# A change to a kernel

A Trainium2 kernel in raw Bass. Each change is traced through the code before it is run; then its result is given, and at the end why.

## The inputs

From the reference program:

~~~python
D_MODEL = 1024
BATCH = 1
SEQ = 256
DEPTH = 2
HEAD_DIM_ATTN = 64
N_HEADS_SB = 8
N_HEADS_DIL = 8
WIDTH_SB = N_HEADS_SB * HEAD_DIM_ATTN
WIDTH_DIL = N_HEADS_DIL * HEAD_DIM_ATTN
ATTN_WIDTH = WIDTH_SB + WIDTH_DIL
DIL_CONFIGS = ((128, 1), (512, 4), (2048, 16))
Q_BLOCK = 128
NUM_BUCKETS = 32
MAX_DISTANCE = 2048
N_HEADS_MLSTM = 8
HEAD_DIM_MLSTM = D_MODEL // N_HEADS_MLSTM
MLSTM_WIDTH = N_HEADS_MLSTM * HEAD_DIM_MLSTM
MLSTM_CHUNK = 128
CONV_WIDTH = 4
FORGET_BIAS_LO = 3.0
FORGET_BIAS_HI = 6.0
D_FF = 2816
N_EVEN = (DEPTH + 1) // 2
N_ODD = DEPTH // 2
EPS = 1e-6
N_EVEN_2 = (DEPTH + 1) // 2
N_ODD_2 = DEPTH // 2
HEAD_DIM = 64
NEG = -1e30
BIG = 1e30
NORM_EPS = 1e-6
N_BUCKETS = 32
MAX_DISTANCE_2 = 1024
N_BIAS_HEADS = 8
NSA_HEADS = 8
NSA_KV_HEADS = 2
NSA_GROUP = NSA_HEADS // NSA_KV_HEADS
CMP_LEN = 32
CMP_STRIDE = 16
CMP_HIDDEN = 256
SLC_BLOCK = 64
SLC_TOPN = 16
NSA_WINDOW = 512
NSA_QBLOCK = 128
MOBA_HEADS = 8
MOBA_BLOCK = 256
MOBA_TOPK = 3
MLA_HEADS = 4
def setup_inputs(seed=0):
    out = dict(first_inputs(seed))
    for name, value in second_inputs(seed + 1).items():
        if name != "x":
            out[name + "_2"] = value
    return out
def setup_inputs(seed=0):
    import zlib
    import numpy as np
    out = dict(_drawn_inputs(seed))
    spreads = {}
    factors = {'mlstm_head_g': 3.473,
     'rel_table_2': 3.129,
     'final_norm_2': 8.362,
     'norm_mix_2': 8.0,
     'norm_ffn_2': 3.498,
     'nsa_pos_k_2': 8.0,
     'nsa_pos_v_2': 8.0,
     'nsa_ck_w1_2': 4.53,
     'nsa_ck_w2_2': 5.074,
     'mla_q_norm_2': 8.0,
     'mla_kv_norm_2': 8.0,
     'mla_w_q_up_2': 3.111,
     'swa_sinks_2': 46.57}
    for name, (base, spread) in spreads.items():
        noise = np.random.default_rng([zlib.crc32(name.encode()), seed]).standard_normal(out[name].shape)
        drawn = base * np.exp(spread * noise) if base else spread * noise
        out[name] = jnp.asarray(drawn.astype(out[name].dtype))
    for name, factor in factors.items():
        out[name] = (out[name] * factor).astype(out[name].dtype)
    return out
~~~

## The kernel

This version passes the check below. Parts that the changes do not touch are left out, as marked.

~~~python
import math
from contextlib import ExitStack
import numpy as np
import concourse.bass as bass
from concourse import mybir
F32 = mybir.dt.float32
F32R = mybir.dt.float32r
ALU = mybir.AluOpType
ACT = mybir.ActivationFunctionType
AX = mybir.AxisListType
P = 128
T = 256
TT = T // P
D = 1024
KT = D // P
DH = 64
H = 8
# ... lines 18 to 20 left out
FE = 512
EC = FE // 256
W3 = 3 * P
NCMP = 15
NEG = -1e30
# ... lines 26 to 28 left out
GAINBUFS = 4
# ... lines 30 to 37 left out
    scaled = np.log(np.maximum(d, 1).astype(np.float32) / np.float32(16)) / np.float32(math.log(max_distance / 16))
    log_part = 16 + (scaled * np.float32(16)).astype(np.int32)
    return np.where(d < 16, d, np.minimum(log_part, 31))
C_IDENT = 0
# ... lines 42 to 50 left out
C_EPS = C_LOWER + 16
# ... lines 52 to 58 stand in the diff
    c[:, C_IDENT:C_IDENT + P] = np.eye(P)
    c[:, C_MSTRICT:C_MSTRICT + P] = (j > p)[:, :P]
    for at, mask in ((C_STICK, np.where(j > p, 0, NEG)), (C_MINCL, j >= p)):
# ... lines 62 to 67 left out
    inv = np.float32(10000.0) ** (-np.arange(0, 64, 2, dtype=np.float32) / np.float32(64))
# ... lines 69 to 71 left out
    a = np.arange(4)
# ... lines 73 to 78 stand in the diff
    count = (d <= 128) * 1 + (d % 4 == 0) * 1 + (d % 16 == 0) * 1
# ... lines 80 to 83 left out
    rows = np.zeros((32, 5, W3), np.float32)
# ... lines 85 to 92 left out
def spread(ap, axis, n):
    dims = [list(x) for x in ap.ap]
    return bass.AP(ap.tensor, ap.offset, dims[:axis] + [[0, n]] + dims[axis:])
def build(nc, I, out):
    ctx = ExitStack()
    with ctx:
        def sb(name, shape, dt=F32):
# ... lines 100 to 109 left out
        nrm = sb("nrm", [P, TT, D])
        xh = sb("xh", [P, KT, T], F32R)
        xl = sb("xl", [P, KT, T], F32R)
        const = sb("const", [P, NCONST])
# ... lines 114 to 116 left out
        biasT = sb("biasT", [P, H, W3])
        big_addr = -(-nc.sbuf_base // 32) * 32
        big = sb("big", [P, 8192])
# ... lines 120 to 126 left out
        small = sb("small", [P, 512])
        aux = sb("aux", [P, 1664])
# ... lines 129 to 132 left out
        psum = ctx.enter_context(nc.psum_tensor("psum", [P, 8, 512], F32))
# ... lines 134 to 144 left out
        piece_used = sem("piece_used")
# ... lines 146 to 155 left out
        bias_in = sem("bias_in")
# ... lines 157 to 177 left out
        zeroed = sem("keys_padded")
# ... lines 179 to 182 left out
        scaled = sem("outputs_scaled")
# ... lines 184 to 192 left out
        comp_pe, comp_act, comp_dve = trio("compress")
        cmp_pe, cmp_act, cmp_dve = trio("cmp")
# ... lines 195 to 208 left out
        ident = const[:, C_IDENT:C_IDENT + P]
        def cols(w, c0, n):
            return w[:, c0:c0 + n].rearrange("(k p) n -> p k n", p=P)
        def slot(n, shape):
            k, w = shape
            return ring[n % RING][:, 0:k * w].rearrange("p (k w) -> p k w", k=k)
# ... lines 215 to 233 left out
        GU, DN, GUM = (KT, 256), (2, D), (KT // 2, FE)
# ... lines 235 to 263 left out
        wide_flat = wide[:, :, :, :].rearrange("p a h w -> p (a h w)")
# ... lines 265 to 267 left out
        S_NMX, S_SUM, S_INV = 88, 104, 120
        S_G = 136
        S_COL, S_THR, S_DEN = 184, 200, 216
        S_MG = 136
# ... lines 272 to 277 stand in the diff
        pad_b = [bias_flat[0:8, W3 + 512 * i:W3 + 512 * (i + 1)] for i in range(2)]
# ... lines 279 to 285 left out
        M_PRE, M_V = 0, 4096
# ... lines 287 to 293 stand in the diff
            return big[:, at:at + TT * w].rearrange("p (t w) -> p t w", t=TT)
        def big_t(at, m):
            return big[:, at + m * T:at + (m + 1) * T]
        def t2(at, scale=1.0):
            return [("TT", 0, 256, big[:, at:at + 512], scale)]
        def zpad(tile, pairs, scale=1.0):
            return ("Z", 0, pairs * P, tile, scale)
        def n1(dst, c=0, scale=1.0):
            return ("N", c, dst.shape[2], dst, scale)
# ... lines 303 to 309 left out
        def gview(at):
            return small[:, at:at + 48].rearrange("p (t w) -> p t w", t=TT)
        PROJ = {
# ... lines 313 to 321 left out
            "even": [qgroup(0, N_Q, 0.125), qgroup(1, N_Q, 0.125),
# ... lines 323 to 329 stand in the diff
            "odd": [[n1(big_n(O_CQ, 256))], [n1(big_n(O_CKV, P)), n1(big_n(O_KR, 64), P)],
# ... lines 331 to 333 left out
        PROJ_AT, at = {}, 0
# ... lines 335 to 343 left out
        def pair_heads(qat, keys):
            def products(p, t):
                q, n = big[:, qat + p * T + t * P:qat + p * T + (t + 1) * P], (t + 1) * P
                return [(0, 2 * n, q, padded(keys, p)[:, :, 0:n], True, True)]
            return products
# ... lines 349 to 353 left out
        def mla_heads(p, t):
            got, n = [], (t + 1) * P
            for i, h in enumerate(next_to(p)):
                qrT = aux[0:64, A_QRT + h * T + t * P:A_QRT + h * T + (t + 1) * P]
                got.append((i * n, i * n + n, big_t(O_QNT, h)[:, t * P:(t + 1) * P], big_t(O_KNT, h)[:, 0:n], True, False))
# ... lines 359 to 377 stand in the diff
                            lambda h, t: big_n(O_V, P)[:, t, 64 * (h // 4):64 * (h // 4) + 64],
                            H, 64, 512, pad=S_PAD + 32),
        }
        PADDED = [name for name in SOFT if SOFT[name]["pad"] is not None]
        at, steps = 0, 0
        for i, spec in enumerate(SOFT.values()):
# ... lines 384 to 389 stand in the diff
        stream = []
        def add(name, *args, gains=0, pieces=()):
            STAGES.append((name, args, gains))
            stream.extend(pieces)
# ... lines 394 to 420 left out
        for layer in range(2):
            add("norm", "ada", gains=3)
# ... lines 423 to 432 stand in the diff
                add("latent", pieces=[("one", cols(I["mla_w_q_up_2"][0], 0, 768), (2, 768)),
# ... lines 434 to 442 left out
        seen, INSTANCE = {}, []
        for name, _, _ in STAGES:
            INSTANCE.append(seen.get(name, 0))
            seen[name] = INSTANCE[-1] + 1
        GAINS = []
# ... lines 448 to 466 left out
        def boundary(eng, s):
# ... lines 468 to 473 stand in the diff
        @block.sync
        def _(sp):
            def load(n, src, shape):
                if n >= RING:
                    sp.wait_ge(piece_used, n - RING + 1)
                sp.dma_start(slot(n, shape), src).then_inc(loaded[n % RING], 16)
# ... lines 480 to 509 left out
        def _(pool):
# ... lines 511 to 577 left out
            for s, (name, args, used) in enumerate(STAGES):
                if name == "setup":
# ... lines 580 to 583 left out
                    for i in range(3):
                        pool.dma_start(rowbuf[i], spread(onerow[i], 1, P)).then_inc(rows_out, 16)
# ... lines 586 to 588 left out
                if name == "project":
                    for tile in {"attn": (big[:, QA:QA + 2048], big[:, KD:KD + 2048]),
# ... lines 591 to 596 stand in the diff
                    small_in(aux[0:64, 16:144], I["mlstm_conv_w"][0].rearrange("j (t p) -> (j t) p", p=P))
# ... lines 598 to 617 left out
                for _ in range(used):
                    if g < len(GAINS):
# ... lines 620 to 634 stand in the diff
        def early(s):
# ... lines 636 to 648 left out
                eng.wait_ge(tile_done, ran(s, "residual") + 1)
# ... lines 650 to 674 left out
        R_LOC, R_SLOTW, R_AFF = 800, 808, 900
# ... lines 676 to 689 left out
        hid = nrm[:, :, :].rearrange("p t (h w) -> p t h w", h=H)
# ... lines 691 to 698 stand in the diff
            def mm(out_, lhsT, rhs, start, stop, **kw):
                return pe.matmul(out_, lhsT, rhs, start=start, stop=stop, **kw)
            def piece_in(n):
                pe.wait_ge(loaded[n % RING], slot_count(n))
            def used(last, n):
                last.then_inc(piece_used, 1)
                pe.wait_ge(piece_used, n + 1)
                pe.nop().then_inc(split, 1)
# ... lines 707 to 827 left out
            def stick(s, k):
# ... lines 829 to 852 left out
                pe.wait_ge(zeroed, 4)
# ... lines 854 to 860 left out
            def soft_attention(s, k, names):
                run = pairs_of(names)
# ... lines 863 to 869 stand in the diff
                def scores_read(name, p):
                    pe.wait_ge(biased, SOFT[name]["step0"] + SOFT[name]["steps"] * p + 2)
# ... lines 872 to 881 left out
                def values(name, p, side):
# ... lines 883 to 885 left out
                    if p == 0 and side == 0:
                        pe.wait_ge(scaled, 2 * a["index"])
                    pt, c = PT[side], slice(h * a["dv"], (h + 1) * a["dv"])
# ... lines 889 to 903 stand in the diff
                pe.wait_ge(extra_in, EXTRA["mlstm"])
# ... lines 905 to 951 left out
            def residual(s, k, kind, coef):
                if k == 0:
# ... lines 954 to 1014 stand in the diff
# ... lines 1015 to 1091 left out
            def moe(s, k, layer):
# ... lines 1093 to 1209 left out
                give_back(3)
# ... lines 1211 to 1218 stand in the diff
                    fns[name](s, INSTANCE[s], *args)
                boundary(pe, s + 1)
        @block.scalar
        def _(act):
            steps = [0]
            def link(ins):
                steps[0] += 1
                ins.then_inc(act_step, 1)
                act.wait_ge(act_step, steps[0])
            def high_part(n, shape):
                act.wait_ge(loaded[n % RING], slot_count(n))
                if n >= PARTS:
                    act.wait_ge(piece_used, n - PARTS + 1)
                w = shape[0] * shape[1]
                act.activation(wh[n % PARTS][:, 0:w], ring[n % RING][:, 0:w], ACT.Copy).then_inc(high, 1)
# ... lines 1234 to 1346 left out
            def project(s, k, name):
                widths = WIDTHS[name]
                act.wait_ge(ada_out, 16 * {"attn": 3, "mlstm": 9}.get(name, 12))
                for j, pieces in enumerate(PROJ[name]):
# ... lines 1351 to 1354 left out
                    for kind, c, m, dst, scale in pieces:
# ... lines 1356 to 1365 left out
                        elif kind == "Z":
                            n = m // P
                            both_ = dst.rearrange("p (j h t) -> p j h t", j=n, h=2)
                            src = psum[:, b, at:at + n * T].rearrange("p (j t) -> p j t", j=n)
                            act.activation(both_[0:64, :, 0, :], src[0:64], ACT.Copy, scale=scale)
                            dst, src = both_[64:P, :, 1, :], src[64:P]
                            at += n * T
                        else:
                            dst = dst.rearrange("p (i o t) -> p i o t", i=2, o=2)
# ... lines 1375 to 1381 stand in the diff
                    high_part(PIECE0[s] + j, GU)
                early_highs(s)
            def residual(s, k, kind, coef):
# ... lines 1385 to 1410 left out
            def soft_attention(s, k, names):
                run = pairs_of(names)
                for i, (name, p) in enumerate(run):
# ... lines 1414 to 1421 left out
                    act.wait_ge(p_turned, 2 * j + 1)
# ... lines 1423 to 1434 stand in the diff
                link(act.activation(aux[0:8, A_L:A_L + T], aux[0:8, A_L:A_L + T], ACT.Exp, scale=-1.0))
# ... lines 1436 to 1445 left out
            def mlstm(s, k):
                def outputs(h):
                    act.wait_ge(ml_pe, 3 * h + 5 if h < H - 1 else 3 * H)
                    act.activation(raw[:, :, h, :], psum[:, 4 + h % 2, 0:2 * VW].rearrange("p (t w) -> p t w", t=TT),
                                   ACT.Copy).then_inc(ml_act, 1)
                for h in range(H):
                    act.wait_ge(ml_dve, 4 * h + 2)
                    act.activation(mE[h % 2], mE[h % 2], ACT.Exp, scale=-1.0).then_inc(ml_act, 1)
                    if h >= 1:
# ... lines 1455 to 1475 stand in the diff
                                   accum_out=stat[:, t:t + 1])
# ... lines 1477 to 1482 left out
                act.wait_ge(piece_used, n + 1)
# ... lines 1484 to 1497 left out
            def router(s, k):
                for t in range(TT):
                    act.activation(rows_h[:, t, :], nrm[:, t, :], ACT.Copy).then_inc(rows_high, 1)
                act.wait_ge(route_pe, 3 * k + 1)
                act.activation(route[0:E, R_AFF:R_AFF + T], psum[0:E, 0, 0:T], ACT.Sigmoid).then_inc(route_act, 1)
                act.activation(stat[:, 7:8], const[:, C_EPS:C_EPS + 1], ACT.Silu)
            def final(s, k):
                norm(s, k, None)
# ... lines 1506 to 1513 stand in the diff
                    fns[name](s, INSTANCE[s], *args)
# ... lines 1515 to 1517 left out
            act.dma_start(out.rearrange("(t p) d -> p t d", p=P), nrm[:, :, :]).then_inc(out_done, 16)
            act.wait_ge(out_done, 16)
        @block.vector
        def _(dve):
            steps = [0]
            def link(ins):
                steps[0] += 1
                ins.then_inc(dve_step, 1)
                dve.wait_ge(dve_step, steps[0])
            def mark(ins, signal, value):
                ins.then_inc(signal, 1)
                dve.wait_ge(signal, value)
            def tt(out_, a, b, op):
                return dve.tensor_tensor(out_, a, b, op)
# ... lines 1532 to 1606 left out
            def low_part(s, n, shape):
                dve.wait_ge(high, SPLIT0[s] + n - PIECE0[s] + 1)
                w = shape[0] * shape[1]
                tt(low[n % RING][:, 0:w], ring[n % RING][:, 0:w], wh[n % PARTS][:, 0:w].bitcast(F32), ALU.subtract)\
                    .then_inc(split, 1)
# ... lines 1612 to 1772 left out
            def biased_scores(name, p):
                a = SOFT[name]
                if a["bias"] and p == 0:
                    dve.wait_ge(bias_in, {"dilated": 32, "sliding": 96}.get(name, 64))
                j, at = a["pair0"] + p, a["step0"] + a["steps"] * p
                ha, hb = a["pair"](p)
# ... lines 1779 to 1785 stand in the diff
                                             in0=psum[:, bank, 0:2 * (hi - lo)].rearrange("p (h w) -> p h w", h=2),
                                             scalar=a["scale"], in1=add, op0=ALU.mult, op1=ALU.add).then_inc(biased, 1)
# ... lines 1788 to 1799 left out
            def scaled_values(name):
# ... lines 1801 to 1805 left out
                if a["pad"] is not None:
                    total = small[:, a["pad"] + 16:a["pad"] + 32].rearrange("p (t h) -> p h t", t=TT)
                    dve.wait_ge(pad_act, PADDED.index(name) + 1)
# ... lines 1809 to 1814 left out
                for t in range(TT):
# ... lines 1816 to 1822 stand in the diff
                        link(tt(part, y, f, ALU.mult))
# ... lines 1824 to 1832 stand in the diff
                    if j:
                        dve.wait_ge(headout, 2 * j)
                    dve.tensor_copy(PT[1][:, :], psum[:, 3, 0:W3]).then_inc(p_read_dve, 1)
                    if i + 2 < len(run):
# ... lines 1837 to 1845 stand in the diff
# ... lines 1846 to 1873 left out
            def mlstm(s, k):
# ... lines 1875 to 1907 left out
                dve.tensor_reduce(den[:, 1, :], sq[:, 1], AX.X, ALU.add).then_inc(ml_dve, 1)
# ... lines 1909 to 1912 left out
                for t in range(TT):
                    ins = tt(nrm[:, t, :], nrm[:, t, :], gain[g % GAINBUFS][:, :], ALU.mult)
                    if t == TT - 1:
                        mark(ins, gain_used, g + 1)
# ... lines 1917 to 1968 stand in the diff
# ... lines 1969 to 2081 left out
            def final(s, k):
# ... lines 2083 to 2090 stand in the diff
                if name in fns:
# ... lines 2092 to 2105 left out
    I = {name: nc.dram_tensor(f"in_{name}", a.shape, F32, kind="ExternalInput").ap() for name, a in arrays.items()}
# ... lines 2107 to 2110 left out
~~~

## The check

Each version is built for the chip and then run in the instruction-level simulator with its race detector on. The run must end, and the outputs must be finite and agree with the reference within bounds. A version can fail by a data race, a semaphore race, a deadlock, NaN or inf, wrong values, a read of memory that it has not written, or a refusal by the build. The simulator fills memory that was never written with NaN and refuses most reads of bytes that still belong to an earlier tile.

## Change 1, to the kernel above

~~~diff
--- before.py
+++ after.py
@@ -52,7 +52,8 @@
 C_FLIP = C_EPS + 1
 C_IOTA = C_FLIP + P
 C_EPS4 = C_IOTA + P
-NCONST = C_EPS4 + 1
+C_BLOCK = C_EPS4 + 1
+NCONST = C_BLOCK + H
 def shape_constants():
     c = np.zeros((P, NCONST), np.float32)
     p, j = np.arange(P)[:, None], np.arange(T)[None, :]
@@ -73,6 +74,7 @@
     c[:, C_LOWER:C_LOWER + 16] = (a[None, :] < a[:, None]).reshape(1, 16)
     c[:, C_EPS] = EPS
     c[:, C_EPS4] = 4 * EPS
+    c[:, C_BLOCK:C_BLOCK + H] = p // 16 == np.arange(H)[None, :]
     c[:, C_FLIP:C_FLIP + P] = np.eye(P)[::-1]
     c[:, C_IOTA:C_IOTA + P] = np.arange(P)[None, :]
     d = 255 - np.arange(W3)
@@ -272,6 +274,7 @@
         S_PAD = 440
         S_RW, S_R = 232, 360
         S_SOFT = (88, 232)
+        S_CMP = (280, 296, 312)
         R_DIL, R_REL, R_PAD, R_PADMASK, R_END = 0, W3, 5 * W3, 5 * W3 + 512, 5 * W3 + 1024
         bias_flat = biasT[:, :, :].rearrange("p h w -> p (h w)")
         PAD_AE = 4096
@@ -287,7 +290,7 @@
         N_Q, N_KC, N_VC, N_VS, N_VW, N_KS, N_KW, N_QB, N_VB = 0, 1024, 1280, 1536, 1792, 2048, 2560, 3072, 4096
         WIDE_K = 4096
         N_F = 5632
-        (N_POS, N_U, N_GT, N_KCMP, N_VCMP) = (6656, 6720, 7232, 7360, 7376)
+        N_POS, N_U, N_GT, N_KCMP, N_CS, N_CPT, N_GV = 6656, 6720, 7232, 7360, 7392, 7648, 7904
         (O_Q, O_K, O_V, O_CQ, O_CKV, O_KR, O_QM, O_KVM, O_QNT, O_KNT) = (
             0, 1024, 1280, 1536, 2048, 2304, 2432, 3968, 6016, 7040)
         def big_n(at, w):
@@ -323,7 +326,7 @@
                      [("T", 0, P, big_t(N_KC, 0), 1.0), ("T", P, P, big_t(N_VC, 0), 1.0)],
                      [zpad(big[:, N_KS:N_KS + 512], 1), n1(big_n(N_VS, P), P)],
                      [zpad(big[:, N_KW:N_KW + 512], 1), n1(big_n(N_VW, P), P)],
-                     [n1(gview(S_G))],
+                     [("N", 0, 24, gview(S_G), None)],
                      t2(N_QB, 0.125), t2(N_QB + 512, 0.125),
                      [zpad(wide_flat[:, WIDE_K:WIDE_K + 1024], 2)], [zpad(wide_flat[:, WIDE_K + 1024:WIDE_K + 2048], 2)],
                      n256(N_VB, 512, 0), n256(N_VB, 512, 1)],
@@ -359,19 +362,19 @@
                 got.append((i * n, i * n + n, qrT, aux[0:64, A_KRT:A_KRT + n], False, True))
             return got
         vmla = big_n(O_KVM, 1024).rearrange("p t (h w) -> p t h w", h=MH)
-        def soft(products, pair, v, heads, dv, dst, bias=True, scale=1.0, pad=None, gate=None):
+        def soft(products, pair, v, heads, dv, dst, bias=True, scale=1.0, pad=None, gate=None, added=False):
             return dict(products=products, pair=pair, v=v, heads=heads, pairs=heads // 2, dv=dv, dst=dst, bias=bias,
-                        scale=scale, pad=pad, gate=gate)
+                        scale=scale, pad=pad, gate=gate, added=added)
         SOFT = {
             "dilated": soft(pair_heads(QD, big[:, KD:KD + 2048]), next_to,
                             lambda h, t: big_n(VD, 512)[:, t, 64 * h:64 * h + 64], H, 64, 512),
+            "moba": soft(pair_heads(N_QB, wide_flat[:, WIDE_K:WIDE_K + 2048]), next_to,
+                         lambda h, t: big_n(N_VB, 512)[:, t, 64 * h:64 * h + 64], H, 64, 512),
             "selected": soft(group_heads(N_Q, big[:, N_KS:N_KS + 512]), across,
                              lambda h, t: big_n(N_VS, P)[:, t, 64 * (h // 4):64 * (h // 4) + 64], H, 64, 0, gate=1),
             "window": soft(group_heads(N_Q, big[:, N_KW:N_KW + 512]), across,
                            lambda h, t: big_n(N_VW, P)[:, t, 64 * (h // 4):64 * (h // 4) + 64],
-                           H, 64, 0, gate=2, pad=S_PAD),
-            "moba": soft(pair_heads(N_QB, wide_flat[:, WIDE_K:WIDE_K + 2048]), next_to,
-                         lambda h, t: big_n(N_VB, 512)[:, t, 64 * h:64 * h + 64], H, 64, 512),
+                           H, 64, 0, gate=2, pad=S_PAD, added=True),
             "mla": soft(mla_heads, next_to, lambda h, t: vmla[:, t, h, P:2 * P], MH, P, 0, bias=False,
                         scale=192.0 ** -0.5),
             "sliding": soft(group_heads(O_Q, wide_flat[:, WIDE_K:WIDE_K + 512]), across,
@@ -384,6 +387,9 @@
             spec["index"], spec["pair0"], spec["step0"], spec["steps"] = i, at, steps, 4 if spec["pad"] is None else 5
             spec["nmx"], spec["sum"], spec["inv"] = (S_SOFT[i % 2] + 16 * j for j in range(3))
             at, steps = at + spec["pairs"], steps + spec["pairs"] * spec["steps"]
+        EVEN_RUN = ("moba", "selected", "window")
+        def low_bank(name, j):
+            return 6 if name in EVEN_RUN else 6 + j % 2
         def pairs_of(names):
             return [(name, p) for name in names for p in range(SOFT[name]["pairs"])]
         STAGES = []
@@ -423,10 +429,9 @@
             add("turn")
             if layer == 0:
                 add("project", "even", pieces=linear_slots(I["ev_w_in_2"][0], EVEN_IN))
-                add("compress", pieces=[("one", w1[half * 1024:half * 1024 + 1024, :].rearrange("(k p) n -> p k n", p=P), GU)
-                                        for w1 in (I["nsa_ck_w1_2"][0], I["nsa_cv_w1_2"][0]) for half in range(2)])
-                add("cmp")
-                add("soft", ("selected", "window", "moba"))
+                add("soft", EVEN_RUN, pieces=[("one", w1[half * 1024:half * 1024 + 1024, :]
+                                               .rearrange("(k p) n -> p k n", p=P), GU)
+                                              for w1 in (I["nsa_ck_w1_2"][0], I["nsa_cv_w1_2"][0]) for half in range(2)])
                 mixer_end(I["ev_w_out_2"][0], ("residual", "gate", None))
             else:
                 add("project", "odd", pieces=linear_slots(I["od_w_in_2"][0], ODD_IN))
@@ -468,6 +473,7 @@
             if not JOINED[s]:
                 eng.drain().then_inc(crossed, 1)
                 eng.wait_ge(crossed, CROSSED[s])
+        ZEROED = {"dilated": 4, "moba": 10, "mla": 12}
         def ran(s, *names):
             return sum(n in names for n, _, _ in STAGES[:s])
         block = ctx.enter_context(nc.Block())
@@ -591,6 +597,10 @@
                                  "even": (big[:, N_KS:N_KS + 1024], wide_flat[:, WIDE_K:WIDE_K + 2048]),
                                  "odd": (wide_flat[:, WIDE_K:WIDE_K + 512],)}.get(args[0], ()):
                         pad_keys(tile)
+                    if args[0] == "even":
+                        pool.wait_ge(zeroed, ZEROED["moba"] - 2)
+                        pool.memset(big[:, N_KCMP:N_KCMP + 32], 0.0).then_inc(zeroed, 1)
+                        pool.memset(big[:, N_GV:N_GV + 256], 0.0).then_inc(zeroed, 1)
                 if name == "project" and args[0] == "mlstm":
                     small_in(aux[0:8, 0:1], I["mlstm_b_gates"][0, 0:8].rearrange("(p a) -> p a", a=1))
                     small_in(aux[0:8, 1:2], I["mlstm_b_gates"][0, 8:16].rearrange("(p a) -> p a", a=1))
@@ -620,15 +630,16 @@
                         load_gain(g)
                         g += 1
         PIECE0, n_piece, extra = [], 0, iter(())
-        SLOTS = {"outproj": 4, "compress": 4, "latent": 2}
+        def raw_pieces(name, args):
+            return 2 if name == "latent" else 4 if name == "soft" and args[0] == EVEN_RUN else 0
         SQ0, n_sq = [], 0
         for name, args, _ in STAGES:
             PIECE0.append(n_piece)
             SQ0.append(n_sq)
             n_piece += (3 * args[0] if name == "ffn" else 6 * E if name == "moe" else len(PROJ[args[0]]) if name == "project"
-                        else SLOTS.get(name, 0))
+                        else 4 if name == "outproj" else raw_pieces(name, args))
             n_sq += 2 if name in ("norm", "final") or (name == "residual" and args[0] == "norm") else 0
-        SPLIT0 = [PIECE0[s] - sum(SLOTS.get(n, 0) for n, _, _ in STAGES[:s] if n != "outproj")
+        SPLIT0 = [PIECE0[s] - sum(raw_pieces(n, a) for n, a, _ in STAGES[:s])
                   for s in range(len(STAGES))]
         SPREAD0 = [sum(a[0] in ("ada", "gate") for n, a, _ in STAGES[:s] if n in ("norm", "residual"))
                    for s in range(len(STAGES))]
@@ -691,8 +702,10 @@
         qm = big[:, O_QM:O_QM + 1536].rearrange("p (t h w) -> p t h w", t=TT, h=MH)
         blocksF = [big[:, N_F + 480 * i:N_F + 480 * (i + 1)].rearrange("p (j v n) -> p j v n", j=16, v=2)
                    for i in range(2)]
-        cS = wide_flat[:, 0:256].rearrange("p (h t n) -> p h t n", h=H, t=TT)
-        cPT = wide_flat[:, 1024:3072]
+        cS = big[:, N_CS:N_CS + 256].rearrange("p (t h n) -> p t h n", t=TT, h=H)
+        cPT = big[:, N_CPT:N_CPT + 256]
+        kcmp = big[:, N_KCMP:N_KCMP + 32]
+        vblock = big[:, N_U:N_U + 512]
         cqT = wide_flat[:, 0:3 * T].rearrange("p (k t) -> p k t", t=T)
         @block.tensor
         def _(pe):
@@ -863,7 +876,7 @@
                 def scores(name, p):
                     a = SOFT[name]
                     j = a["pair0"] + p
-                    for t, bank in ((1, j % 2), (0, 6 + j % 2)):
+                    for t, bank in ((1, j % 2), (0, low_bank(name, j))):
                         for lo, hi, q, key, first, end in a["products"](p, t):
                             last = mm(psum[:, bank, lo:hi], q, key, first, end)
                     last.then_inc(score, 1)
@@ -889,15 +902,25 @@
                     mm(psum[:, 4, c], pt[:, 0:P], a["v"](h, 0), True, True)
                     mm(psum[:, 5, c], pt[:, P:T], a["v"](h, 0), True, False)
                     mm(psum[:, 5, c], pt[:, T:W3], a["v"](h, 1), False, True).then_inc(headout, 1)
-                pe.wait_ge(zeroed, {"dilated": 4, "selected": 8, "mla": 10}[names[0]])
+                pe.wait_ge(zeroed, ZEROED[names[0]])
+                even = names == EVEN_RUN
+                if even:
+                    turn_positions()
                 scores(*run[0])
+                if even:
+                    scores_read(*run[0])
                 scores(*run[1])
+                if even:
+                    for part in range(2):
+                        hidden_blocks(s, part)
                 for i, pair in enumerate(run):
                     turn_probs(*pair, 0)
                     turn_probs(*pair, 1)
                     if i + 2 < len(run):
-                        scores_read(*pair)
+                        scores_read(*run[i + 1] if even else pair)
                         scores(*run[i + 2])
+                    if even:
+                        compressed(s, i)
                     values(*pair, 0)
                     values(*pair, 1)
             def gates(s, k):
@@ -954,61 +977,59 @@
                     turn_pads()
                 if kind == "gate":
                     spread_vector(GAIN0[s], 4).then_inc(spread_pe, 1)
-            def compress(s, k):
+            def turn_positions():
                 pe.wait_ge(extra_in, EXTRA["even"])
-                pe.transpose(psum[:, 0, 0:32], aux[0:32, 0:P], ident[0:32, 0:32])
-                pe.transpose(psum[:, 0, 32:64], aux[0:32, P:2 * P], ident[0:32, 0:32]).then_inc(comp_pe, 1)
-                pe.wait_ge(comp_dve, 9)
-                for i in range(2):
-                    for half in range(2):
-                        n = PIECE0[s] + 2 * i + half
-                        piece_in(n)
-                        w = slot(n, GU)
-                        for kt in range(KT):
-                            j = half * KT + kt
-                            last = mm(psum[0:30, 1 + i, 0:256], blocksF[i][:, j, :, :], w[:, kt, :],
-                                      j == 0, j == 15)
-                        used(last, n)
-                pe.wait_ge(comp_act, 1)
-                for i in range(2):
-                    for half in range(2):
-                        at = N_U + 256 * i + P * half
-                        last = pe.transpose(psum[:, 3, (2 * i + half) * 30:(2 * i + half + 1) * 30],
-                                            big[0:30, at:at + P], ident[0:30, 0:30])
-                last.then_inc(comp_pe, 1)
-                pe.wait_ge(comp_dve, 10)
-                for v in range(2):
-                    for half in range(2):
-                        g = N_GT + 30 * half + NCMP * v
-                        mm(psum[64 * v:64 * v + 64, 4, 0:NCMP], aux[:, 256 + 64 * half:320 + 64 * half],
-                           big[:, g:g + NCMP], half == 0, half == 1)
-                for v in range(2):
-                    for half in range(2):
-                        g = N_GT + 60 + 30 * half + NCMP * v
-                        last = mm(psum[0:NCMP, 5, 64 * v:64 * v + 64], big[:, g:g + NCMP],
-                                  aux[:, 384 + 64 * half:448 + 64 * half], half == 0, half == 1)
-                last.then_inc(comp_pe, 1)
-            def cmp_attention(s, k):
-                for h in range(H):
-                    p0, c = 64 * (h // 4), N_Q + (h % 4) * T
+                pe.transpose(psum[:, 7, 0:32], aux[0:32, 0:P], ident[0:32, 0:32])
+                pe.transpose(psum[:, 7, 32:64], aux[0:32, P:2 * P], ident[0:32, 0:32]).then_inc(comp_pe, 1)
+            def hidden_blocks(s, part):
+                i, half = part // 2, part % 2
+                pe.wait_ge(comp_dve, 5 + 4 * i)
+                n = PIECE0[s] + part
+                piece_in(n)
+                w = slot(n, GU)
+                for kt in range(KT):
+                    j = half * KT + kt
+                    last = mm(psum[0:30, 7, 256 * i:256 * i + 256], blocksF[i][:, j, :, :], w[:, kt, :], j == 0, j == 15)
+                used(last, n)
+            def compressed(s, i):
+                if i < 2:
+                    hidden_blocks(s, 2 + i)
+                if i == 3:
+                    pe.wait_ge(comp_act, 1)
+                    for part in range(4):
+                        at = N_U + P * part
+                        last = pe.transpose(psum[:, 7, part * 30:(part + 1) * 30], big[0:30, at:at + P],
+                                            ident[0:30, 0:30])
+                    last.then_inc(comp_pe, 1)
+                if i == 4:
+                    pe.wait_ge(comp_dve, 10)
+                    for v in range(2):
+                        for half in range(2):
+                            g = N_GT + 30 * half + NCMP * v
+                            mm(psum[64 * v:64 * v + 64, 7, 0:NCMP], aux[:, 256 + 64 * half:320 + 64 * half],
+                               big[:, g:g + NCMP], half == 0, half == 1)
+                    for v in range(2):
+                        for half in range(2):
+                            g = N_GV + 64 * (2 * half + v)
+                            last = mm(psum[64 * v:64 * v + 64, 7, 64:128], big[:, g:g + 64],
+                                      aux[:, 384 + 64 * half:448 + 64 * half], half == 0, half == 1)
+                    last.then_inc(comp_pe, 1)
+                if i == 5:
+                    pe.wait_ge(comp_dve, 13)
+                    for g in range(4):
+                        for t in range(TT):
+                            q, at = N_Q + g * T + t * P, 32 * (2 * g + t)
+                            last = mm(psum[:, 7, at:at + 32], big[:, q:q + P], kcmp, True, True)
+                    last.then_inc(cmp_pe, 1)
+                if i == 7:
+                    pe.wait_ge(cmp_act, 1)
                     for t in range(TT):
-                        at = (2 * h + t) * 16
-                        last = mm(psum[:, (0, 7)[h // 4], at:at + NCMP], big[p0:p0 + 64, c + t * P:c + (t + 1) * P],
-                                  big[p0:p0 + 64, N_KCMP:N_KCMP + NCMP], True, True)
-                last.then_inc(cmp_pe, 1)
-                pe.wait_ge(cmp_act, 2)
-                for i in range(2 * H):
-                    last = pe.transpose(psum[0:NCMP, 1 + i // 4, (i % 4) * P:(i % 4 + 1) * P],
-                                        cS[:, i // 2, i % 2, 0:NCMP], ident)
-                last.then_inc(cmp_pe, 1)
-                pe.wait_ge(cmp_act, 3)
-                for h in range(H):
-                    for t in range(TT):
-                        i = 2 * h + t
-                        v = N_VCMP + 64 * (h // 4)
-                        last = mm(psum[:, 5 + t, 64 * h:64 * h + 64], cPT[0:NCMP, i * P:(i + 1) * P],
-                                  big[0:NCMP, v:v + 64], True, True)
-                last.then_inc(cmp_pe, 1)
+                        last = pe.transpose(psum[:, 7, t * P:(t + 1) * P], cS[:, t].rearrange("p h n -> p (h n)"), ident)
+                    last.then_inc(cmp_pe, 1)
+                if i in (8, 9):
+                    t = i - 8
+                    pe.wait_ge(cmp_dve, 2 + t)
+                    mm(psum[:, 7, :], cPT[:, t * P:(t + 1) * P], vblock, True, True).then_inc(cmp_pe, 1)
             def latent(s, k):
                 pe.wait_ge(lat_dve, 1)
                 for t in range(TT):
@@ -1211,8 +1232,7 @@
                 give_back_last()
             fns = {"setup": setup, "turn": turn, "ffn": ffn, "moe": moe, "project": project, "outproj": outproj,
                    "stick": stick, "soft": soft_attention, "gates": gates, "mlstm": mlstm, "norm": norm,
-                   "residual": residual, "compress": compress, "cmp": cmp_attention, "latent": latent,
-                   "router": router}
+                   "residual": residual, "latent": latent, "router": router}
             pe.wait_ge(const_in, 16)
             for s, (name, args, _) in enumerate(STAGES):
                 if name in fns:
@@ -1375,7 +1395,10 @@
                             src = psum[64:P, b, :].rearrange("p (i t) -> p i t", i=2)
                             act.activation(dst[:, :, 1, :], src, ACT.Copy, scale=scale)
                             dst, src = dst[:, :, 0, :], psum[0:64, b, :].rearrange("p (i t) -> p i t", i=2)
-                        last = act.activation(dst, src, ACT.Copy, scale=scale)
+                        if scale is None:
+                            last = act.activation(dst, src, ACT.Sigmoid)
+                        else:
+                            last = act.activation(dst, src, ACT.Copy, scale=scale)
                     last.then_inc(proj_read, 1)
             def outproj(s, k):
                 for j in range(len(early(s)), 4):
@@ -1423,12 +1446,19 @@
                     if j:
                         act.wait_ge(headout, 2 * j - 1)
                     act.activation(PT[0][:, :], psum[:, 2, 0:W3], ACT.Copy).then_inc(p_read_act, 1)
+                    if names == EVEN_RUN and i == 2:
+                        act.wait_ge(piece_used, PIECE0[s] + 4)
+                        act.activation(big[0:30, N_U:N_U + 512], psum[0:30, 7, :], ACT.Gelu_apprx_tanh)\
+                            .then_inc(comp_act, 1)
+                    if names == EVEN_RUN and i == 6:
+                        act.wait_ge(cmp_dve, 1)
+                        act.activation(cS, cS, ACT.Exp).then_inc(cmp_act, 1)
                     if p == a["pairs"] - 1 and a["pad"] is not None:
                         act.wait_ge(pad_dve, PADDED.index(name) + 1)
                         act.activation(small[:, S_R:S_R + 16], small[:, S_R:S_R + 16], ACT.Exp).then_inc(pad_act, 1)
                     if i == len(run) - 2:
                         for j, shape in enumerate(early(s + 2)):
-                            high_part(PIECE0[s] + j, shape)
+                            high_part(PIECE0[s + 2] + j, shape)
             def gates(s, k):
                 act.wait_ge(gates_dve, 2)
                 link(act.activation(aux[0:8, A_L:A_L + T], aux[0:8, A_F:A_F + T], ACT.Abs))
@@ -1455,21 +1485,10 @@
                         outputs(h - 1)
                     if h == 3:
                         for j, shape in enumerate(early(s + 2)):
-                            high_part(PIECE0[s] + j, shape)
+                            high_part(PIECE0[s + 2] + j, shape)
                 outputs(H - 1)
                 act.wait_ge(ml_dve, 4 * H + 1)
                 root_mean(small[:, S_DEN:S_DEN + 16], P).then_inc(ml_act, 1)
-            def compress(s, k):
-                act.wait_ge(piece_used, PIECE0[s] + 4)
-                act.activation(big[0:30, N_U:N_U + 512].rearrange("p (a b) -> p a b", a=2), psum[0:30, 1:3, 0:256],
-                               ACT.Gelu_apprx_tanh).then_inc(comp_act, 1)
-            def cmp_attention(s, k):
-                act.activation(gview(S_G), gview(S_G), ACT.Sigmoid).then_inc(cmp_act, 1)
-                act.wait_ge(cmp_dve, 1)
-                act.activation(cS, cS, ACT.Exp).then_inc(cmp_act, 1)
-                act.wait_ge(cmp_pe, 2)
-                act.activation(cPT[0:NCMP, :], psum[0:NCMP, 1:5, :].rearrange("p b w -> p (b w)"), ACT.Copy)\
-                    .then_inc(cmp_act, 1)
             def latent(s, k):
                 for t in range(TT):
                     act.activation(nrm[:, t, 0:256], big_n(O_CQ, 256)[:, t, :], ACT.Square,
@@ -1506,8 +1525,7 @@
             ones = const[:, C_ONES:C_ONES + 1]
             fns = {"setup": setup, "norm": norm, "turn": turn, "ffn": ffn, "moe": moe, "project": project,
                    "outproj": outproj, "residual": residual, "stick": stick, "soft": soft_attention, "gates": gates,
-                   "mlstm": mlstm, "compress": compress, "cmp": cmp_attention, "latent": latent,
-                   "router": router, "final": final}
+                   "mlstm": mlstm, "latent": latent, "router": router, "final": final}
             act.wait_ge(const_in, 16)
             for s, (name, args, _) in enumerate(STAGES):
                 if name in fns:
@@ -1779,7 +1797,7 @@
                 hs = slice(ha, hb + 1, hb - ha)
                 nmx = small[:, a["nmx"]:a["nmx"] + 16].rearrange("p (h t) -> p h t", t=TT)
                 dve.wait_ge(score, j + 1)
-                tiles = ((1, P, W3, j % 2), (0, 0, P, 6 + j % 2))
+                tiles = ((1, P, W3, j % 2), (0, 0, P, low_bank(name, j)))
                 for t, lo, hi, bank in tiles:
                     add = biasT[:, hs, lo:hi] if a["bias"] else spread(const[:, C_CAUSAL + lo:C_CAUSAL + hi], 1, 2)
                     dve.scalar_tensor_tensor(out=wide[:, 0, hs, lo:hi],
@@ -1816,7 +1834,7 @@
                     y = psum[:, 4 + t, :].rearrange("p (h w) -> p h w", h=heads)
                     o = nrm[:, t, a["dst"]:a["dst"] + 512].rearrange("p (h w) -> p h w", h=heads)
                     f = spread(inv[:, :, t], 2, dv)
-                    if a["gate"] is None:
+                    if not a["added"]:
                         tt(o, y, f, ALU.mult).then_inc(scaled, 1)
                     else:
                         part = wide_flat[:, 3072 + 512 * t:3584 + 512 * t].rearrange("p (h w) -> p h w", h=heads)
@@ -1824,9 +1842,15 @@
                         dve.wait_ge(scaled, 2 * a["index"])
                         tt(o, o, part, ALU.add).then_inc(scaled, 1)
             def soft_attention(s, k, names):
-                run = pairs_of(names)
+                run, even = pairs_of(names), names == EVEN_RUN
+                if even:
+                    positions()
                 biased_scores(*run[0])
+                if even:
+                    blocks(0)
                 biased_scores(*run[1])
+                if even:
+                    blocks(1)
                 for i, (name, p) in enumerate(run):
                     j = SOFT[name]["pair0"] + p
                     dve.wait_ge(p_turned, 2 * j + 2)
@@ -1837,9 +1861,11 @@
                         biased_scores(*run[i + 2])
                     if i == len(run) - 1:
                         for j, shape in enumerate(early(s + 2)):
-                            low_part(s, PIECE0[s] + j, shape)
+                            low_part(s + 2, PIECE0[s + 2] + j, shape)
                     if p == SOFT[name]["pairs"] - 1:
                         scaled_values(name)
+                    if even:
+                        compressed(i)
             def gate_of(c):
                 return gview(S_G).rearrange("p t (h c) -> p h t c", c=3)[:, :, :, c]
             def gates(s, k):
@@ -1917,52 +1943,66 @@
                     else:
                         link(ins)
                 tt(nrm[:, :, :], nrm[:, :, :], oM, ALU.mult)
-            def compress(s, k):
-                pos = big[:, N_POS:N_POS + 64]
+            def positions():
                 dve.wait_ge(comp_pe, 1)
-                mark(dve.tensor_copy(pos, psum[:, 0, 0:64]), comp_dve, 1)
-                for i, at in enumerate((N_KC, N_VC)):
+                mark(dve.tensor_copy(big[:, N_POS:N_POS + 64], psum[:, 7, 0:64]), comp_dve, 1)
+                dve.memset(cS, NEG)
+            def blocks(i):
+                at = (N_KC, N_VC)[i]
+                for v in range(2):
+                    for odd in range(2):
+                        p0 = 64 * v
+                        part = big[p0:p0 + 64, at + odd:at + odd + 1]
+                        tokens = bass.AP(part.tensor, part.offset, [list(part.ap[0]), [2, 16], [16, NCMP]])
+                        place = big[p0:p0 + 64, N_POS + 32 * i + odd:N_POS + 32 * i + 32:2]
+                        tt(blocksF[i][64 * odd:64 * odd + 64, :, v, :], tokens, spread(place, 2, NCMP), ALU.add)\
+                            .then_inc(comp_dve, 1)
+            def compressed(i):
+                mx, sums, inv = (small[:, at:at + 16].rearrange("p (t h) -> p t h", t=TT) for at in S_CMP)
+                if i == 3:
+                    dve.wait_ge(comp_pe, 2)
+                    for part in range(4):
+                        to = big[:, N_GV + 64 * part:N_GV + 64 * part + 64].rearrange("p (a n) -> p a n", a=4)
+                        at = 60 + NCMP * part
+                        dve.tensor_copy(to[:, :, 0:NCMP], spread(psum[:, 7, at:at + NCMP], 1, 4))
+                    dve.tensor_copy(big[:, N_GT:N_GT + 60], psum[:, 7, 0:60]).then_inc(comp_dve, 1)
+                if i == 4:
+                    dve.wait_ge(comp_pe, 3)
                     for v in range(2):
-                        for odd in range(2):
-                            p0 = 64 * v
-                            part = big[p0:p0 + 64, at + odd:at + odd + 1]
-                            tokens = bass.AP(part.tensor, part.offset, [list(part.ap[0]), [2, 16], [16, NCMP]])
-                            place = pos[p0:p0 + 64, 32 * i + odd:32 * i + 32:2]
-                            tt(blocksF[i][64 * odd:64 * odd + 64, :, v, :], tokens, spread(place, 2, NCMP), ALU.add)\
-                                .then_inc(comp_dve, 1)
-                dve.wait_ge(comp_pe, 2)
-                mark(dve.tensor_copy(big[:, N_GT:N_GT + 120], psum[:, 3, 0:120]), comp_dve, 10)
-                dve.wait_ge(comp_pe, 3)
-                dve.tensor_copy(big[:, N_KCMP:N_KCMP + NCMP], psum[:, 4, 0:NCMP])
-                dve.tensor_copy(big[0:NCMP, N_VCMP:N_VCMP + P], psum[0:NCMP, 5, 0:P])
-            def cmp_attention(s, k):
-                dve.wait_ge(bias_in, 64)
-                link(dve.memset(cS, NEG))
-                dve.wait_ge(cmp_pe, 1)
-                for v in range(2):
-                    g = slice(4 * v, 4 * v + 4)
-                    ps = psum[:, (0, 7)[v], 0:256].rearrange("p (h t n) -> p h t n", h=H, t=TT)
-                    for t, n in ((0, 7), (1, NCMP)):
-                        lo = P * t + 31
-                        link(tt(cS[:, g, t, 0:n], ps[:, g, t, 0:n], biasT[:, g, lo:lo + 16 * (n - 1) + 1:16],
-                                ALU.add))
-                mx = small[:, S_NMX:S_NMX + 16].rearrange("p (h t) -> p h t", t=TT)
-                sums = small[:, S_SUM:S_SUM + 16].rearrange("p (h t) -> p h t", t=TT)
-                inv = small[:, S_INV:S_INV + 16].rearrange("p (h t) -> p h t", t=TT)
-                link(dve.tensor_reduce(mx, cS, AX.X, ALU.max))
-                link(dve.tensor_scalar(mx, mx, -1e20, None, ALU.max))
-                for t in range(TT):
-                    ins = tt(cS[:, :, t, :], cS[:, :, t, :], spread(mx[:, :, t], 2, 16), ALU.subtract)
-                ins.then_inc(cmp_dve, 1)
-                dve.wait_ge(cmp_act, 2)
-                link(dve.tensor_reduce(sums, cS, AX.X, ALU.add))
-                link(dve.tensor_scalar(sums, sums, 1e-30, None, ALU.max))
-                link(dve.reciprocal(inv, sums))
-                link(tt(inv, inv, gate_of(0), ALU.mult))
-                dve.wait_ge(cmp_pe, 3)
-                for t in range(TT):
-                    tt(nrm[:, t, 0:512].rearrange("p (h w) -> p h w", h=H),
-                       psum[:, 5 + t, :].rearrange("p (h w) -> p h w", h=H), spread(inv[:, :, t], 2, 64), ALU.mult)
+                        rows, at = slice(64 * v, 64 * v + 64), N_KCMP + 16 * v
+                        dve.tensor_copy(big[rows, at:at + NCMP], psum[rows, 7, 0:NCMP]).then_inc(comp_dve, 1)
+                    tt(vblock.rearrange("p (h w) -> p h w", h=H), spread(psum[:, 7, 64:128], 1, H),
+                       spread(const[:, C_BLOCK:C_BLOCK + H], 2, 64), ALU.mult).then_inc(comp_dve, 1)
+                if i == 5:
+                    dve.wait_ge(cmp_pe, 1)
+                    ps = psum[:, 7, 0:256].rearrange("p (g t v n) -> p g t v n", g=4, t=TT, v=2)
+                    for v in range(2):
+                        heads = slice(4 * v, 4 * v + 4)
+                        for t, n in ((0, 7), (1, NCMP)):
+                            lo = P * t + 31
+                            ins = tt(cS[:, t, heads, 0:n], ps[:, :, t, v, 0:n],
+                                     biasT[:, heads, lo:lo + 16 * (n - 1) + 1:16], ALU.add)
+                    link(ins)
+                    link(dve.tensor_reduce(mx, cS, AX.X, ALU.max))
+                    link(dve.tensor_scalar(mx, mx, -1e20, None, ALU.max))
+                    tt(cS, cS, spread(mx, 3, 16), ALU.subtract).then_inc(cmp_dve, 1)
+                if i == 7:
+                    dve.wait_ge(cmp_act, 1)
+                    link(dve.tensor_reduce(sums, cS, AX.X, ALU.add))
+                    link(dve.tensor_scalar(sums, sums, 1e-30, None, ALU.max))
+                    link(dve.reciprocal(inv, sums))
+                    link(tt(inv, inv, gview(S_G).rearrange("p t (h c) -> p t h c", c=3)[:, :, :, 0], ALU.mult))
+                    dve.wait_ge(cmp_pe, 2)
+                    dve.tensor_copy(cPT, psum[:, 7, 0:256]).then_inc(cmp_dve, 1)
+                if i in (8, 9):
+                    t = i - 8
+                    part = wide_flat[:, 3072 + 512 * t:3584 + 512 * t].rearrange("p (h w) -> p h w", h=H)
+                    o = nrm[:, t, 0:512].rearrange("p (h w) -> p h w", h=H)
+                    dve.wait_ge(cmp_pe, 3 + t)
+                    ins = tt(part, psum[:, 7, :].rearrange("p (h w) -> p h w", h=H), spread(inv[:, t, :], 2, 64), ALU.mult)
+                    mark(ins, cmp_dve, 3 + t)
+                    dve.wait_ge(scaled, 2 * SOFT["selected"]["index"] + 2)
+                    link(tt(o, o, part, ALU.add))
             def rope(x_, t, tmp):
                 heads = x_.shape[1] if len(x_.shape) == 3 else 0
                 cos = const[:, C_COS + 32 * t:C_COS + 32 * t + 32]
@@ -2083,8 +2123,7 @@
                 norm(s, k, None)
             fns = {"setup": setup, "norm": norm, "turn": turn, "ffn": ffn, "moe": moe, "project": project,
                    "outproj": outproj, "residual": residual, "stick": stick, "soft": soft_attention, "gates": gates,
-                   "mlstm": mlstm, "compress": compress, "cmp": cmp_attention,
-                   "latent": latent, "router": router, "final": final}
+                   "mlstm": mlstm, "latent": latent, "router": router, "final": final}
             dve.wait_ge(const_in, 16)
             dve.wait_ge(x_in, 16)
             for s, (name, args, _) in enumerate(STAGES):
~~~

### Trace

1. The diff, in order.
   - Constants: `C_BLOCK`, 8 columns of `const`.
   - `S_CMP = (280, 296, 312)` in `small`. New `big` offsets N_CS 7392, N_CPT 7648, N_GV 7904.
   - The gate projection gets scale `None`, which becomes Sigmoid in ACT `project`.
   - `SOFT` is reordered to dilated, moba, selected, window, mla, sliding; `added` is set for window only.
   - `EVEN_RUN`; `low_bank` is 6 for all even pairs, freeing bank 7.
   - The four raw pieces move from "compress" to "soft"; `raw_pieces` and `SPLIT0` follow.
   - `ZEROED` is 4/10/12, with two pool memsets.
   - PE, ACT and DVE compress/cmp work is folded into the soft loop on bank 7, over comp_* and cmp_*.
   - `early` pieces are addressed with `PIECE0[s + 2]`.

2. Space and layout. `const` grows 32 bytes per partition, which is small. In `big`, N_U covers 6720..7232, N_GT 7232..7360, kcmp 7360..7392, cS 7392..7648, cPT 7648..7904 and N_GV 7904..8160, below 8192. blocksF ends at 5632+960 = 6592, under N_POS 6656. Nothing overlaps except vblock on N_U, taken in step 7.

3. Zero counts. The old constants 4, 8, 10 with 2, 2 and 1 padded tiles give two increments per tile. The even stage now adds two memset increments, so 10, then 12 for mla. The pool waits for 8, which its own pads supply. PE waits `ZEROED[names[0]]` = 10 before any compressed work, and the DVE writes to N_GV and kcmp come after comp_pe 2 and 3, so they follow the memsets.

4. Is single-buffered bank 6 safe? Prelude: `scores(run[0])`, `scores_read(*run[0])`, `scores(run[1])`. Loop i: `scores_read(*run[i + 1])` before `scores(*run[i + 2])`. The wait is `step0 + steps * p + 2`, both score reads of that pair. Pairs are j = 4..15, so the upper bank alternates 0/1, and its previous reader, run[i], is earlier on the in-order VectorE. For a hang: at PE i=4 the wait is on biased(run[5]), issued in DVE i=3, needing scores of run[5] from PE i=3. No cycle.

5. Start of the stage. PE transposes positions into bank 7 (comp_pe 1); DVE copies them (comp_dve 1); blocks(0) brings it to 5 and blocks(1) to 9. `hidden_blocks` waits `5 + 4 * i`: 5 for parts 0 and 1, 9 for 2 and 3. DVE reaches blocks(1) only after biased(run[1]), whose scores PE issued before hidden_blocks(0). Closed.

6. Bank 7 accumulation. Group i=0 runs entirely in the prelude at columns 0..255. Group i=1 starts at loop i=0 and ends at loop i=1. A `first_mm` clears bits of its whole bank and quadrant, as the Trainium skill's PSUM page states, so any other start in that bank and quadrant between would spoil the sum. Scores use 0, 1 and 6; probabilities 2 and 3; values 4 and 5. None intrudes. Clearing by group i=1 touches only bits of a finished group.

7. Bank 7 afterwards, by loop index.
   - ACT i=2 waits `PIECE0[s] + 4`, reached in PE i=1, then Gelu, comp_act 1.
   - PE i=3 waits that and transposes 4×30 columns, comp_pe 2.
   - DVE i=3 copies, comp_dve 10.
   - PE i=4 waits 10, writes K at columns 0..14 and V at 64..127, comp_pe 3. Each group finishes before the next start.
   - DVE i=4 adds 2+1, comp_dve 13. vblock overwrites N_U only after the transposes that read it.
   - PE i=5 waits 13, writes eight 32-column products, cmp_pe 1.
   - DVE i=5 reads, cmp_dve 1; ACT i=6 exponentiates, cmp_act 1.
   - PE i=7 waits it and transposes, cmp_pe 2; DVE i=7 copies cPT, cmp_dve 2.
   - PE i=8 waits 2, cmp_pe 3; DVE i=8 marks 3; PE i=9 waits 3, cmp_pe 4; DVE i=9 waits 4.
   
   Every writer of bank 7 follows its last reader by a semaphore.

8. Does that chain deadlock with the main loop? DVE i=3 runs `scaled_values(moba)` first, needing values(3), which PE issues after compressed(3). That waits only on ACT i=2. PE values(4) waits scaled 4, given in DVE i=3. PE compressed(5) waits on DVE i=4, which needs scores(6) from PE i=4. ACT i=6 waits on DVE i=5, fed by PE i=5. DVE i=7 scales selected before compressed(7), and PE i=7 waits only for ACT i=6. PE i=8 waits on DVE i=7. All edges point backwards.

9. Algebra. kcmp is block-diagonal: rows 64v, columns 16v. A query column block holds heads g and g+4 on its halves, so output `(g t v n)` is head 4v+g, as read into `heads = 4v..4v+3`. cS transposed gives row 16h+n. V rows are 64v+16a+n = 16(4v+a)+n, and `p // 16` selects head h. N_GV source column 60+15·part with part = 2·half+v matches the transposes. Column 15 of each 16 is zero from the memset, and cS there is NEG, so no unwritten bytes enter the contraction. The bias slice for t=1 ends at 159+224+1 = 384 = W3.

10. Operands. `tt(cS, cS, spread(mx, 3, 16))` has free dims 2×8×16; the Trainium skill's DVE operand page calls tensor_tensor's layout three 3-D patterns, and the partition count is carried separately, so it fits. Each DVE op has at most one PSUM input. `dve.memset(cS, NEG)` is unlinked, but the i=5 writes come after many self-waits on later completions. Memset of `big` by the pool stays in SBUF.

11. Outputs. Scaled counts: moba waits 2, selected 4, window 6. Selected writes `o` directly at i=7. The compressed add waits `2 * 2 + 2` = 6, then is linked. Window adds at i=11. `part` at wide_flat 3072..4095 lies between the score half (8·384 = 3072) and WIDE_K 4096. Its two users are on DVE, separated by links. Score slots: selected p0 overwrites heads 0 and 4 in DVE i=2; head 4 belongs to moba p2, already turned under the `p_turned` wait.

12. Pieces. The soft stage now owns four, so `PIECE0[s + 2]` is the outproj base. `low_part(s + 2, ...)` waits `SPLIT0[s + 2] + j + 1`, with the four raw pieces subtracted, matching the count on `high`. In mlstm, which owns no pieces, the two bases agree.

13. `small`: S_CMP covers 280..327, S_SOFT[1] 232..279, S_G 136..183, S_R from 360. S_RW starts at 232 and its users are left out. Sliding already keeps statistics at 232 in the passing code with padding live, which makes a clash during padding less likely, without proving it. The rule for `JOINED`, which decides whether project and soft are separated by a barrier, is also left out; ACT's gate write and DVE's reads of N_KC lean on it.

14. Weighing: no printed line breaks an order, count or shape. The riskiest access is the reuse of bank 7 by PE at loop i=7 over scores DVE still needs; `pe.wait_ge(cmp_act, 1)`, behind `cmp_dve` 1, closes it. What remains is unseen: the stage barrier and S_RW. The forecast is that the version passes.

Verdict before the run: it passes the check (chance of passing: 77 in 100).

### Result

The version passed the check.

## Why change 1 passed

A near version failed with a data race:

~~~text
RaceCondition: Serialization hazard (Pool instruction with Q7 core 0 writing SBUF partitions 64-79 then Pool instruction with Q7 core 4 writing SBUF partitions 64-79): the earlier instruction is Pool instruction #327 and engine Pool is only synchronized with Pool instructions through #318 when the current instruction issues; two Q7 cores both reading, or both writing, the same 16 SBUF partitions at the same time can corrupt data and hang the Pool engine (seen on trn2 hardware). Make the Pool engine wait for the earlier instruction's completion before it issues the current one.
Earlier instruction:
[cut]
~~~

From that version to this one:

~~~diff
--- before.py
+++ after.py
@@ -474,4 +474,5 @@
                 eng.drain().then_inc(crossed, 1)
                 eng.wait_ge(crossed, CROSSED[s])
+        ZEROED = {"dilated": 4, "moba": 10, "mla": 12}
         def ran(s, *names):
             return sum(n in names for n, _, _ in STAGES[:s])
@@ -598,4 +599,5 @@
                         pad_keys(tile)
                     if args[0] == "even":
+                        pool.wait_ge(zeroed, ZEROED["moba"] - 2)
                         pool.memset(big[:, N_KCMP:N_KCMP + 32], 0.0).then_inc(zeroed, 1)
                         pool.memset(big[:, N_GV:N_GV + 256], 0.0).then_inc(zeroed, 1)
@@ -901,5 +903,5 @@
                     mm(psum[:, 5, c], pt[:, P:T], a["v"](h, 0), True, False)
                     mm(psum[:, 5, c], pt[:, T:W3], a["v"](h, 1), False, True).then_inc(headout, 1)
-                pe.wait_ge(zeroed, {"dilated": 4, "moba": 10, "mla": 12}[names[0]])
+                pe.wait_ge(zeroed, ZEROED[names[0]])
                 even = names == EVEN_RUN
                 if even:
@@ -1457,5 +1459,5 @@
                     if i == len(run) - 2:
                         for j, shape in enumerate(early(s + 2)):
-                            high_part(PIECE0[s] + j, shape)
+                            high_part(PIECE0[s + 2] + j, shape)
             def gates(s, k):
                 act.wait_ge(gates_dve, 2)
@@ -1484,5 +1486,5 @@
                     if h == 3:
                         for j, shape in enumerate(early(s + 2)):
-                            high_part(PIECE0[s] + j, shape)
+                            high_part(PIECE0[s + 2] + j, shape)
                 outputs(H - 1)
                 act.wait_ge(ml_dve, 4 * H + 1)
@@ -1860,5 +1862,5 @@
                     if i == len(run) - 1:
                         for j, shape in enumerate(early(s + 2)):
-                            low_part(s, PIECE0[s] + j, shape)
+                            low_part(s + 2, PIECE0[s + 2] + j, shape)
                     if p == SOFT[name]["pairs"] - 1:
                         scaled_values(name)
~~~

The change adds two Pool memsets behind the padding of the key tiles: `pool.memset(big[:, N_KCMP:N_KCMP + 32], 0.0)` and the same on `N_GV`, both over all 128 partitions. In front of them stands `pool.wait_ge(zeroed, ZEROED["moba"] - 2)`, that is a wait for 8: four counts from earlier padding and four from this stage's two tiles, so all padding has finished.

The near version lacks that wait. It also addresses the early pieces from `PIECE0[s]`, which the message does not concern; the added wait is the only Pool line that differs. Its message names two Pool instructions writing partitions 64-79, one on Q7 core 0 and the next on core 4. Cores are counted from an operand's start partition, so core 0 on 64-79 means a start at 64, and core 4 on 64-79 means a start at 0. The likely pair is the last padding write, on the upper half, and the first new memset; the message prints no names and `pad_keys` is left out.

The deciding rule comes from the message: Pool must wait for the earlier instruction before another core writes the same 16 partitions. The Trainium skill's GPSIMD page supports the ground of it: consecutive Pool instructions are no barrier between cores. The two memsets both start at 0, so each core keeps its partitions.

On a chip. No chip run of this version is shown, and a pass in the simulator leaves that open.

The trace in hindsight. The forecast was right. Step 3 met the deciding line, "The pool waits for 8, which its own pads supply", but used it only for counts; step 2's "Nothing overlaps" concerns bytes, whereas the hazard concerns partitions and cores. Step 14 ranked bank 7 riskiest, so the Pool ordering was not examined as a risk.

Step 4 holds: PE waits in `scores_read(*run[i + 1])` before it overwrites the bank, and the reads of run[i], earlier on the in-order VectorE, are covered by that later count.

Steps 3 and 13 leaned on left-out padding, `S_RW` and `JOINED` lines. The pass settles the doubts of step 13 for the simulator.

To carry over. When a change adds a GpSimd instruction after others that start at a different partition, check that Pool waits for their completion before it, even if the bytes are disjoint.
